# A change to a kernel

A Trainium2 kernel in raw Bass for eight cores. Each change is traced through the code before it is run; then its result is given, and at the end why.

## The inputs

From the reference program:

~~~python
D_MODEL = 1024
BATCH = 1
SEQ = 1024
DEPTH = 1
CHUNK = 64
Q_BLOCK = 128
HEAD_DIM = D_MODEL // 16
N_HEADS_DIFF = D_MODEL // 256
N_HEADS_SB = D_MODEL // 128
DIFF_QK_WIDTH = N_HEADS_DIFF * 2 * HEAD_DIM
DIFF_V_WIDTH = N_HEADS_DIFF * 2 * HEAD_DIM
SB_WIDTH = N_HEADS_SB * HEAD_DIM
N_BRANCHES = 2
IN_WIDTH = 2 * DIFF_QK_WIDTH + DIFF_V_WIDTH + 3 * SB_WIDTH + N_BRANCHES * D_MODEL
D_FF = ((8 * D_MODEL // 3 + 255) // 256) * 256
CONV_WIDTH = 3
N_BUCKETS = 32
MAX_DISTANCE = 128
NORM_EPS = 1e-6
kernel_name = "hybrid_diff_stickbreak_convffn_block"
_drawn_inputs = setup_inputs
def setup_inputs(seed: int = 0) -> dict:
    key = jax.random.key(seed)
    ks = jax.random.split(key, 20)
    f32 = jnp.float32
    nrm = lambda k, shape, s: jax.random.normal(k, shape, f32) * s
    return {
        "x": nrm(ks[0], (BATCH, SEQ, D_MODEL), 1.0),
        "norm_mix_g": 1.0 + nrm(ks[1], (DEPTH, D_MODEL), 0.02),
        "w_in": nrm(ks[2], (DEPTH, D_MODEL, IN_WIDTH), D_MODEL ** -0.5),
        "diff_lambda_q1": nrm(ks[3], (DEPTH, HEAD_DIM), 0.1),
        "diff_lambda_k1": nrm(ks[4], (DEPTH, HEAD_DIM), 0.1),
        "diff_lambda_q2": nrm(ks[5], (DEPTH, HEAD_DIM), 0.1),
        "diff_lambda_k2": nrm(ks[6], (DEPTH, HEAD_DIM), 0.1),
        "diff_subln_g": 1.0 + nrm(ks[7], (DEPTH, 2 * HEAD_DIM), 0.02),
        "rel_bias": nrm(ks[8], (N_BUCKETS, N_HEADS_DIFF), 0.5),
        "w_branch_diff": nrm(ks[9], (DEPTH, DIFF_V_WIDTH, D_MODEL), DIFF_V_WIDTH ** -0.5),
        "w_branch_sb": nrm(ks[10], (DEPTH, SB_WIDTH, D_MODEL), SB_WIDTH ** -0.5),
        "w_out": nrm(ks[11], (DEPTH, D_MODEL, D_MODEL), D_MODEL ** -0.5),
        "norm_ffn_g": 1.0 + nrm(ks[12], (DEPTH, D_MODEL), 0.02),
        "w_ffn_up": nrm(ks[13], (DEPTH, D_MODEL, 2 * D_FF), D_MODEL ** -0.5),
        "ffn_conv_w": nrm(ks[14], (DEPTH, CONV_WIDTH, D_FF), CONV_WIDTH ** -0.5),
        "ffn_conv_b": nrm(ks[15], (DEPTH, D_FF), 0.02),
        "w_ffn_down": nrm(ks[16], (DEPTH, D_FF, D_MODEL), D_FF ** -0.5),
        "norm_final_g": 1.0 + nrm(ks[17], (D_MODEL,), 0.02),
    }
def setup_inputs(seed=0):
    import zlib
    import numpy as np
    out = dict(_drawn_inputs(seed))
    spreads = {}
    factors = {'norm_mix_g': 2.876,
     'diff_lambda_q1': 4.769,
     'diff_lambda_k1': 3.463,
     'diff_lambda_q2': 8.0,
     'diff_subln_g': 6.245,
     'norm_ffn_g': 4.03,
     'ffn_conv_b': 5.586,
     'norm_final_g': 2.871}
    for name, (base, spread) in spreads.items():
        noise = np.random.default_rng([zlib.crc32(name.encode()), seed]).standard_normal(out[name].shape)
        drawn = base * np.exp(spread * noise) if base else spread * noise
        out[name] = __import__('jax').numpy.asarray(drawn.astype(out[name].dtype))
    for name, factor in factors.items():
        out[name] = (out[name] * factor).astype(out[name].dtype)
    return out
~~~

## The kernel

This version passes the check below. Parts that the changes do not touch are left out, as marked.

~~~python
from contextlib import ExitStack
import numpy as np
import concourse.bass as bass
from concourse import mybir
CORES = 8
P = 128
D = 1024
S = 1024
KT = D // P
HD = D // 16
OWN = S // CORES
HALO = 2
Q = OWN + HALO
Q0 = S - Q
# ... lines 15 to 22 left out
WIN = 2 * P
# ... lines 24 to 36 left out
def weight_slots():
    s = []
    def k_blocks(fam, a, b):
        s.extend([("K", fam, i) for i in range(a, b)])
    def v_halves(fam, u):
        s.extend([("V", fam, u, h) for h in range(2)])
# ... lines 43 to 51 stand in the diff
    k_blocks("d", 3, 4)
    one("Q", "d", 3)
    v_halves("d", 1)
    k_blocks("s", 0, 2)
    v_halves("s", 0)
# ... lines 57 to 74 left out
SLOTS = weight_slots()
NS = len(SLOTS)
FIRST_OUT = SLOTS.index(("out", 0))
FIRST_HELD = SLOTS.index(("gate", 2 * KT - HELD))
# ... lines 79 to 85 stand in the diff
    for n in range(NS):
        turn = (n - SHARED) % (RAW_A + RAW_B)
        at.append(n % RAW_A if n < SHARED else (SHARED + turn) % RAW_A if turn < RAW_A else turn)
    for n, b in enumerate(at):
        out.append((b, fills.get(b, 0), last.get(b)))
        fills[b] = fills.get(b, 0) + 1
        last[b] = n
    return out
RAW_AT = raw_places()
def build(nc, t, out):
    ctx = ExitStack()
    def sem(name):
        return ctx.enter_context(nc.semaphore(name))
    def sbuf(stack, name, shape, dtype=f32):
        return stack.enter_context(nc.sbuf_tensor(name, shape, dtype))
    with ctx:
        PS = ctx.enter_context(nc.psum_tensor("PS", [P, 8, 512], f32))
        RA = sbuf(ctx, "RA", [P, RAW_A, 1024])
        WA = sbuf(ctx, "WA", [P, PAIRS, 2, 1024], f32r)
        ident = sbuf(ctx, "ident", [P, P])
        ones = sbuf(ctx, "ones", [P, P])
# ... lines 107 to 116 left out
        keep, g_ffn, g_sub, conv_b, far = (col[n] for n in ("keep", "g_ffn", "g_sub", "conv_b", "far"))
        conv_w = col["conv_w"].rearrange("p (d f) -> p d f", d=3)
        far_h = col["far_h"][0:HROWS, :]
        g_mix = sbuf(ctx, "g_mix", [P, KT])
# ... lines 121 to 126 stand in the diff
        lam = sbuf(ctx, "lam", [P, 1])
        sign = sbuf(ctx, "sign", [P, 1])
        mx2 = sbuf(ctx, "mx2", [P, 2, 2])
        nmax = sbuf(ctx, "nmax", [P, 2])
        esum = sbuf(ctx, "esum", [P, 2])
# ... lines 132 to 139 left out
        HT = sbuf(one, "HT", [P, 2, KT, S], f32r)
        two = ExitStack()
# ... lines 142 to 145 left out
        QZ = sbuf(three, "QZ", [P, 2, NH, HROWS], f32r)
        BT = sbuf(three, "BT", [P, NH, WIN])
        BTH = sbuf(three, "BTH", [HROWS, 2, WIN])
# ... lines 149 to 154 stand in the diff
        three = ExitStack()
        QB = sbuf(three, "QB", [P, NPAIR, 2, 2 * Q], f32r)
        ZC = sbuf(three, "ZC", [P, 4, 2 * Q])
        AB = sbuf(three, "AB", [P, 2, 2 * Q])
        WF = sbuf(three, "WF", [P, 3, 2 * Q])
        SPR = sbuf(three, "SPR", [P, 4, 2, 2 * Q], f32r)
        SU = sbuf(three, "SU", [P, 2, NH * Q])
        three.close()
# ... lines 163 to 170 stand in the diff
        two = ExitStack()
        T2 = sbuf(two, "T2", [P, 2, Q])
        MM = sbuf(two, "MM", [P, KT, Q])
        X1 = sbuf(two, "X1", [P, KT, Q])
# ... lines 175 to 190 left out
        RBW = sbuf(one, "RBW", [P, RAW_B, 1024])
        GD = sbuf(one, "GD", [P, KT, Q])
        GS = sbuf(one, "GS", [P, KT, Q])
# ... lines 194 to 206 stand in the diff
        s_lam, s_lame = sem("st_lambda"), sem("st_lambda_exp")
        s_bt, s_z, s_re = sem("st_bias"), sem("st_zeros"), sem("st_real_rstd")
        p_mm, k_hi = sem("pr_products"), sem("pr_keys_hi")
# ... lines 210 to 238 left out
        def raw(n):
            b = RAW_AT[n][0]
            return RA[:, b, :] if b < RAW_A else RBW[:, b - RAW_A, :]
        def pair(n):
            return WA[:, SPLIT.index(n) % PAIRS]
        def w_loaded(n):
            return raw_ld[RAW_AT[n][0]], 16 * (RAW_AT[n][1] + 1)
        def multiplied(n):
            kind, i = SLOTS[n][0], SLOTS[n][-1]
            if kind == "K":
                return p_mm, group_of[n, 1] + 1
            if kind == "V":
                halves = [m for m in range(n + 1) if SLOTS[m][0] == "V" and SLOTS[m][3] == 0]
                return (p_half, len(halves)) if i == 0 else (p_mm, group_of[n, 3] + 1)
            if kind in ("Q", "gate"):
                return p_mm, group_of[n, 0] + 1
            if kind == "diff_out":
                return p_mm, group_of[n, 1] + 1
# ... lines 257 to 267 stand in the diff
            if n in SPLIT:
                return pair(n).rearrange("p h (k c) -> p h k c", k=k)
            return raw(n).rearrange("p (k c) -> p k c", k=k)
        groups, group_of = [], {}
        turn = 0
        for n, s in enumerate(SLOTS[:FIRST_OUT]):
            if s[0] == "K":
                for c in range(2):
                    group_of[n, c] = len(groups)
                    groups.append(("K", s[1], s[2], c, (turn + c) % 4))
                turn += 2
# ... lines 279 to 285 stand in the diff
                    groups.append(("diff_out", None, 2 * s[1] + c, 0, (turn + c) % 4))
                turn += 2
            elif s[0] in ("Q", "gate"):
                group_of[n, 0] = len(groups)
# ... lines 290 to 294 left out
        def read(g):
            values = groups[g][0] == "V"
            return p_evv if values else p_evd, sum(1 for e in groups[:g + 1] if (e[0] == "V") == values)
        def wait_bank(pe, g):
            before = [e for e in range(g) if groups[e][4] == groups[g][4]]
            if before:
                pe.wait_ge(*read(before[-1]))
        def last_group(*key):
            return max(g for g in range(NG) if groups[g][:len(key)] == key)
        steps = []
        late = []
# ... lines 306 to 313 left out
        def project(n, fill):
            kind = SLOTS[n][0]
            done_or_begun = sum(1 for m in SPLIT if m <= n)
            in_reach = sum(1 for m in SPLIT if m < n + RAW_A)
            his, los = split_to(min(done_or_begun + PAIRS - 1, in_reach, SPLIT.index(LAST_VALUE) + 1))
            steps.extend(his)
            if n == 0:
                steps.extend(los)
                los = []
            parts = 4 if kind in "KV" and n else 1
            for part in range(parts):
                done = list(late)
                late.clear()
                steps.append(("mm", n, part))
                steps.extend([("ev", g) for g in done])
                if fill:
                    steps.extend(fill.pop(0))
                if part == 0:
                    steps.extend(los)
                if n == 0:
                    late.extend([group_of[n, 0], group_of[n, 1]])
                elif kind == "K" and part % 2:
                    late.append(group_of[n, part // 2])
                elif kind == "V" and SLOTS[n][3] == 1:
                    late.append(group_of[n, part])
                elif kind in ("Q", "gate"):
                    late.append(group_of[n, 0])
                elif kind == "diff_out":
# ... lines 342 to 351 left out
        at = {s: [n for n, x in enumerate(SLOTS[:FIRST_OUT]) if x[:2] == s] for s in
              (("K", "d"), ("V", "d"), ("Q", "d"), ("K", "s"), ("V", "s"), ("Q", "s"))}
        n = 0
        def project_to(end, fill=()):
            nonlocal n
            fill = list(fill)
            while n < end:
                project(n, fill)
                n += 1
            for x in fill:
# ... lines 362 to 368 stand in the diff
        project_to(at["Q", "s"][0], diff_pair(1))
        project_to(at["K", "s"][2])
        order = [("sb", s) for s in range(-4, NT + 2)]
# ... lines 372 to 392 left out
        def stream_halves(*more):
            nonlocal n
            first, count = n, len(more) // 2
# ... lines 396 to 435 left out
        def bank(b, w=512):
            return PS[:, b, 0:w]
        def two_banks(b):
            return PS[:, b:b + 2, :].rearrange("p a s -> p (a s)")
# ... lines 440 to 455 left out
        with nc.Block() as block:
            @block.sync
            def _(sp):
                def x_load(k):
                    sp.dma_start(XT[:, k, :], t["xt"][k]).then_inc(x_ld[k], 16)
                def w_load(n):
                    if RAW_AT[n][2] is not None:
                        sp.wait_ge(*raw_free(RAW_AT[n][2]))
# ... lines 464 to 480 stand in the diff
                sp.dma_start(PR[0:HROWS, 1, 0:WIN], t["win_mask_h"]).then_inc(bt_ld, 16)
                for n in range(4, NS):
                    w_load(n)
                    if SLOTS[n] == ("a", 3):
                        sp.wait_ge(b_av, NT)
                        sp.dma_start(GF[:, :], t["norm_final_g"].rearrange("(a n) -> a n", a=1)
                                     .to_broadcast((P, D))).then_inc(gf_ld, 16)
                for c in (1, 0):
                    at = slice(c * 512, (c + 1) * 512)
                    sp.wait_ge(o_y[c], 1)
                    sp.dma_start(out[:, at], ZR[:, at]).then_inc(o_st, 16)
                sp.wait_ge(o_st, 2 * 16)
# ... lines 493 to 499 stand in the diff
                    if i >= PAIRS:
# ... lines 501 to 534 stand in the diff
                        act.wait_ge(p_mm, g + 1)
                        if fam == "d":
                            act.wait_ge(p_sc, 2 * i + part + 1)
                        else:
                            act.wait_ge(d_ex, [6, 6, 12, 12][i])
                        act.activation(KB[i][:, 0, part * 512:(part + 1) * 512], bank(b),
                                       ACT.Copy).then_inc(k_hi, 1)
                    elif kind == "V":
# ... lines 543 to 547 left out
                        for x in range(2):
                            k = 2 * part + x
                            last = act.activation(VB[i][:, k, :], PS[:, b, x * 256:(x + 1) * 256], ACT.Copy,
                                                  scale=rr[:, 2, k:k + 1])
                        last.then_inc(p_evv, 1)
                    elif kind == "Q":
                        act.wait_ge(*read(g))
                        if fam == "d":
                            act.activation(QD[:, i, 0, :], QF[:, i % 2, :], ACT.Copy).then_inc(q_hi, 2)
                        else:
                            act.wait_ge(s_z, 1)
                            for r in range(2):
                                act.activation(QB[64 * r:64 * r + 64, i, 0, r * Q:(r + 1) * Q],
                                               QF[64 * r:64 * r + 64, i % 2, :], ACT.Copy).then_inc(q_hi, 1)
                def score(i, n):
# ... lines 563 to 567 left out
                    act.activation(PR[0:rows, n, :], two_banks(4 + 2 * n)[0:rows, :], ACT.Exp,
                                   bias=nmax[0:rows, n:n + 1],
                                   accum_out=esum[0:rows, n:n + 1]).then_inc(d_ex, 1 if r >= 0 else 2)
                def turn_(i):
                    _, u, r = item(i)
                    if r < 0:
# ... lines 574 to 576 left out
                        act.activation(HS[:, :, :].rearrange("p (a k) c -> p a k c", a=2), halo_cols(MAP),
                                       ACT.Copy).then_inc(d_h2, 1)
# ... lines 579 to 585 left out
                def av(i):
# ... lines 587 to 590 left out
                def subln():
# ... lines 592 to 595 left out
                    for c in range(2):
                        act.activation(SU[:, 1, c * 2 * Q:(c + 1) * 2 * Q], bank(6 + c, 2 * Q), ACT.Ln,
                                       bias=eps[:, 0:1], scale=1.0 / P).then_inc(n_rt, 1)
                    act.wait_ge(n_rt, 2)
                    act.activation(SU[:, 1, :], SU[:, 1, :], ACT.Exp, scale=-0.5).then_inc(n_rc, 1)
                def sb(s):
                    if 0 <= s + 3 < NT and tiles[s + 3][1] < KT - 2:
# ... lines 603 to 606 left out
                        act.activation(ZC[:, x % 4, :], bank(4 + x % 2, 2 * Q), ACT.Copy,
                                       scale=rr[:, 1, tiles[x][1]:tiles[x][1] + 1]).then_inc(b_zc, 1)
# ... lines 609 to 616 left out
                    if 0 <= s + 2 < NT:
                        x = s + 2
                        act.wait_ge(b_e, x + 1)
                        act.activation(AB[:, x % 2, :], AB[:, x % 2, :], ACT.Ln, bias=1.0).then_inc(b_ln, 1)
                def y_last():
                    act.wait_ge(b_av, NT)
                    act.activation(Y[0:64, NH + NPAIR - 1, :], PS[0:64, 7, 0:Q], ACT.Copy).then_inc(b_yl, 1)
                def sigmoid():
                    act.wait_ge(*read(NG - 1))
                    for gates in (GD, GS):
                        act.activation(gates[:, :, :], gates[:, :, :], ACT.Sigmoid).then_inc(m_sg, 1)
                def norm_x(b):
                    act.wait_ge(o_x, b + 1)
                    act.activation(H2[:, b, :], X1[:, b, :], ACT.Copy, scale=g_ffn[:, b:b + 1]).then_inc(r_h, 1)
                    act.activation(X1S[:, b, :], X1[:, b, :], ACT.Square).then_inc(r_sq, 1)
                def norm2():
                    act.preload_act_table_set("natural_log_exp_and_others")
                    act.wait_ge(r_ss, 1)
                    act.activation(RS[:, 0, :], bank(6, Q), ACT.Ln, bias=eps[:, 0:1], scale=1.0 / D).then_inc(r_rt, 1)
                    act.wait_ge(r_rt, 1)
                    act.activation(RS[:, 1, :], RS[:, 0, :], ACT.Exp, scale=-0.5).then_inc(r_rc, 1)
                def conv(f):
# ... lines 639 to 641 left out
                    act.activation(FC[:, f % 2, :], FA[:, f % 2, HALO:Q], ACT.Identity,
                                   scale=conv_w[:, 2, f:f + 1], bias=conv_b[:, f:f + 1]).then_inc(f_c0, 1)
                def gelu(f):
# ... lines 645 to 649 left out
                    act.activation(GH[:, f % 4, 0, :], FP[:, f % 2, :], ACT.Copy).then_inc(f_h, 1)
                def final():
                    act.preload_act_table_set("natural_log_exp_and_others")
                    for c in range(2):
                        act.wait_ge(o_z, c + 1)
                        act.activation(junk[:, :], ZR[:, c * 512:(c + 1) * 512], ACT.Square,
                                       accum_out=ssq[:, c:c + 1]).then_inc(o_sq, 1)
                        act.wait_ge(o_sq, c + 1)
                    act.wait_ge(o_su, 1)
                    act.activation(ssq[:, 3:4], ssq[:, 2:3], ACT.Ln, bias=eps[:, 0:1], scale=1.0 / D).then_inc(o_rt, 1)
                    act.wait_ge(o_rt, 1)
                    act.activation(ssq[:, 0:1], ssq[:, 3:4], ACT.Exp, scale=-0.5).then_inc(o_rs, 1)
                    act.wait_ge(o_rs, 1)
                    act.wait_ge(o_g, 1)
                    act.activation(ZR[:, 512:1024], ZG, ACT.Copy, scale=ssq[:, 0:1]).then_inc(o_y[1], 1)
# ... lines 665 to 691 stand in the diff
                                      ALU.mult).then_inc(s_lam, 1)
# ... lines 693 to 698 stand in the diff
                    dve.scalar_tensor_tensor(lam[:, :], lam_e[:, 0:1], LAMBDA_INIT, lam_e[:, 1:2],
                                             ALU.add, ALU.subtract).then_inc(s_lam, 1)
                    dve.wait_ge(s_lam, 3)
                    dve.tensor_scalar(sign[MAP:2 * MAP, :], lam[MAP:2 * MAP, :], -1.0, None,
                                      ALU.mult).then_inc(s_lam, 1)
                    dve.tensor_scalar(g_sub_s[:, :], g_sub[:, :], 1.0 - LAMBDA_INIT, None, ALU.mult).then_inc(s_lam, 1)
                    dve.wait_ge(bt_ld, 4 * 16)
                    for h in range(NH):
                        dve.scalar_tensor_tensor(BT[:, h, :], BT[:, h, :], far[:, h:h + 1], PR[:, 0, 0:WIN],
                                                 ALU.subtract, ALU.add).then_inc(s_bt, 1)
                    for u in range(2):
                        dve.scalar_tensor_tensor(BTH[:, u, :], BTH[:, u, :], far_h[:, u:u + 1],
                                                 PR[0:HROWS, 1, 0:WIN], ALU.subtract, ALU.add).then_inc(s_bt, 1)
                def ev(g):
                    kind, fam, i, part, b = groups[g]
                    at = slice(part * 512, (part + 1) * 512)
# ... lines 715 to 717 left out
                    if kind == "K":
                        if fam == "d":
                            if g == 0:
                                dve.wait_ge(s_rb, 1)
                            dve.tensor_tensor(bank(b), bank(b), RB[:, at], ALU.mult).then_inc(p_sc, 1)
                        dve.wait_ge(k_hi, sum(1 for e in groups[:g + 1] if e[0] == "K"))
                        dve.tensor_tensor(KB[i][:, 1, at], bank(b), KB[i][:, 0, at].bitcast(f32),
                                          ALU.subtract).then_inc(p_evd, 1)
                    elif kind == "Q":
                        if (fam, i) == ("d", 0):
                            dve.wait_ge(s_rb, 2)
                        dve.scalar_tensor_tensor(QF[:, i % 2, :], bank(b, Q), SCALE, RBQ[:, :],
                                                 ALU.mult, ALU.mult).then_inc(p_evd, 1)
                        if fam == "d":
                            dve.wait_ge(q_hi, 2 * i + 2)
                            dve.tensor_tensor(QD[:, i, 1, :], QF[:, i % 2, :], QD[:, i, 0, :].bitcast(f32),
                                              ALU.subtract).then_inc(q_lo, 1)
# ... lines 735 to 740 left out
                        for r in range(2 if fam == "s" else 0):
                            rows, at = slice(64 * r, 64 * r + 64), slice(r * Q, (r + 1) * Q)
# ... lines 743 to 750 left out
                def score(i, n):
# ... lines 752 to 762 left out
                    for c, (part, bias) in enumerate(((far_z, far_pad), (z[:, S - WIN:], win))):
                        dve.tensor_tensor_reduce(part, part, bias, 1.0, 3 * NEG, ALU.add, ALU.max,
                                                 accum_out=mx2[0:rows, n, c:c + 1]).then_inc(d_m, 1 if r >= 0 else 2)
# ... lines 766 to 791 left out
                def turn_(i):
# ... lines 793 to 811 left out
                def sb(s):
# ... lines 813 to 859 left out
                def merge(i):
                    at = slice(2 * i, 2 * i + 2)
# ... lines 862 to 877 left out
                def read_a(f):
# ... lines 879 to 882 left out
                    dve.tensor_tensor(FA[:, f % 2, :], bank(2 * (f % 2), Q), RS[:, 1, :], ALU.mult).then_inc(f_as, 1)
                def conv(f):
                    a, c = FA[:, f % 2, :], FC[:, f % 2, :]
                    dve.wait_ge(f_c0, f + 1)
                    dve.scalar_tensor_tensor(c, a[:, 1:1 + OWN], conv_w[:, 1, f:f + 1], c,
                                             ALU.mult, ALU.add).then_inc(f_c1, 1)
                    dve.wait_ge(f_c1, f + 1)
                    dve.scalar_tensor_tensor(c, a[:, 0:OWN], conv_w[:, 0, f:f + 1], c,
                                             ALU.mult, ALU.add).then_inc(f_c2, 1)
                def read_b(f):
# ... lines 893 to 895 left out
                    dve.tensor_tensor(FB[:, f % 2, :], bank(2 * (f % 2) + 1, OWN), RS[:, 1, HALO:Q],
                                      ALU.mult).then_inc(f_bs, 1)
                def gelu(f):
# ... lines 899 to 903 left out
                    dve.tensor_tensor(FP[:, f % 2, :], FC[:, f % 2, :], FB[:, f % 2, :], ALU.mult).then_inc(f_p, 1)
                    dve.wait_ge(f_h, f + 1)
                    dve.tensor_tensor(GH[:, f % 4, 1, :], FP[:, f % 2, :], GH[:, f % 4, 0, :].bitcast(f32),
                                      ALU.subtract).then_inc(f_l, 1)
                def rows():
                    dve.wait_ge(x_tr, 2)
                    dve.tensor_copy(XR[:, :], two_banks(6)).then_inc(x_rd, 1)
                def final():
                    dve.wait_ge(gf_ld, 16)
                    dve.wait_ge(x_rd, 1)
                    for c in range(2):
                        at = slice(c * 512, (c + 1) * 512)
                        dve.wait_ge(f_o, c + 1)
                        dve.tensor_tensor(ZR[:, at], bank(4 + c), XR[:, at], ALU.add).then_inc(o_z, 1)
                    dve.wait_ge(o_sq, 2)
                    dve.tensor_tensor(ssq[:, 2:3], ssq[:, 0:1], ssq[:, 1:2], ALU.add).then_inc(o_su, 1)
                    dve.wait_ge(o_rs, 1)
                    dve.scalar_tensor_tensor(ZR[:, 0:512], ZR[:, 0:512], ssq[:, 0:1], GF[:, 0:512],
                                             ALU.mult, ALU.mult).then_inc(o_y[0], 1)
                run = {"ev": ev, "score": score, "turn": turn_, "scales": scales, "bias": bias,
                       "sub_y": sub_y, "sb": sb, "y_last": y_last, "sigmoid": sigmoid,
# ... lines 925 to 931 stand in the diff
            def _(pool):
                pool.memset(ones[:, :], 1.0).then_inc(s_mem, 1)
                pool.memset(eps[:, :], EPS).then_inc(s_mem, 1)
                pool.memset(sign[:, :], 1.0).then_inc(s_mem, 1)
                pool.memset(ident[:, :], 0.0).then_inc(s_mem, 1)
                pool.memset(tri[:, :], 1.0).then_inc(s_mem, 1)
                pool.memset(QZ[:, :, :, :].rearrange("p a h c -> p (a h c)").bitcast(f32), 0.0).then_inc(s_mem, 1)
                pool.wait_ge(s_mem, 6)
                pool.affine_select(out=ident[:, :], in_=ident[:, :], compare_op=ALU.not_equal, fill=1.0,
                                   base=0, pattern=[[-1, P]], channel_multiplier=1).then_inc(s_mem, 1)
# ... lines 942 to 945 left out
                for k in range(KT):
                    pool.tensor_scalar(HQ[:, k, :], XO[:, k, :], g_mix[:, k:k + 1], None, ALU.mult).then_inc(h_q, 1)
# ... lines 948 to 951 left out
                def av(i):
# ... lines 953 to 957 left out
                    pool.tensor_copy(AT[:, :, 0:HALO], HA[:, :, HALO * r:HALO * r + HALO]).then_inc(d_hc, 1)
                def final():
# ... lines 960 to 962 left out
                    pool.tensor_tensor(ZG, ZR[:, 512:1024], GF[:, 512:1024], ALU.mult).then_inc(o_g, 1)
                run = {"zero_q": zero_q, "final": final}
                for step in steps:
                    if step[0] == "turn" and item(step[1])[2] >= 0:
                        av(step[1])
                    elif step[0] in run:
                        run[step[0]](*step[1:])
            @block.tensor
            def _(pe):
# ... lines 972 to 1014 stand in the diff
                    if part == 0:
                        wait_weights(pe, n)
                    if kind == "K":
                        c, kh = divmod(part, 2)
# ... lines 1019 to 1028 left out
                            last.then_inc(p_mm, 1)
                    elif kind == "V":
                        kh = s[3]
                        g = group_of[n, part]
# ... lines 1033 to 1038 stand in the diff
                                for i, j in ((0, 0), (0, 1), (1, 0)):
                                    last = pe.matmul(PS[:, groups[g][4], x * 256:(x + 1) * 256],
                                                     HT[:, j, 4 * kh + k, kt * P:(kt + 1) * P], w[:, i, k, :],
                                                     start=kh == 0 and x == 0 and k == 0 and i == j,
# ... lines 1043 to 1057 left out
                    else:
                        g = group_of[n, 0]
                        w = w_view(n, KT)
                        if (kind, s[1], s[-1]) == ("Q", "d", 0):
                            pe.wait_ge(h_q, KT)
                        wait_bank(pe, g)
                        for k in range(KT):
# ... lines 1065 to 1070 stand in the diff
                        pe.wait_ge(d_hs, u + 1)
                    else:
                        pe.wait_ge(d_t0, 2 * u + r + 1)
                        pe.wait_ge(d_t1, 2 * u + r + 1)
                def score(i, n):
                    rows, u, r = item(i)
                    m = 2 * i + n
                    at = slice(64 * n, 64 * n + 64)
                    if i in (0, 3) and n == 0:
                        pe.wait_ge(q_lo, 2 * (2 * u + 2))
                        pe.wait_ge(*read(last_group("K", "d", 2 * u + 1)))
# ... lines 1082 to 1089 stand in the diff
                            pe.wait_ge(d_y, heads_before(i))
                    for c in range(2):
                        heads = [2 * u + r] if r >= 0 else [2 * u, 2 * u + 1]
                        for h in heads:
# ... lines 1094 to 1107 left out
                def turn_(i):
# ... lines 1109 to 1116 left out
                def av(i):
# ... lines 1118 to 1121 left out
                    pe.wait_ge(*read(last_group("V", "d", u)))
# ... lines 1123 to 1126 left out
                def subln():
# ... lines 1128 to 1132 left out
                def sb(s):
# ... lines 1134 to 1240 left out
                def down(n, f):
                    w = pair(n)
                    wait_weights(pe, n)
                    for c, a, b in ((0, 0, 0), (0, 0, 1), (1, 0, 0), (1, 0, 1), (0, 1, 0), (1, 1, 0)):
                        if c == b == 0:
                            pe.wait_ge((f_h, f_l)[a], f + 1)
                        last = pe.matmul(bank(4 + c), GH[:, f % 4, a, :], w[:, b, c * 512:(c + 1) * 512],
                                         start=f == 0 and a == b, stop=f == NF - 1 and a == 1)
                        if f == NF - 1 and a == 1:
# ... lines 1250 to 1256 stand in the diff
                    if step[0] in run:
                        run[step[0]](*step[1:])
def lay_out_weights(a):
# ... lines 1260 to 1264 left out
    for n, s in enumerate(SLOTS):
        kind = s[0]
# ... lines 1267 to 1274 left out
        elif kind in ("diff_out", "sb_out"):
# ... lines 1276 to 1295 left out
def masks(core):
    first = S - OWN * (core + 1)
    key = np.arange(S)
    row = np.arange(Q0, S)
    pad = np.where(key < first, NEG, 0.0).astype(np.float32)
    strict = np.where((key[:, None] >= row[None, :]) | (key[:, None] < first), NEG, 0.0)
    chunk = np.where((key[None, :] // CHUNK > row[:, None] // CHUNK) | (key[None, :] < first), NEG, 0.0)
    win = chunk[:, S - WIN:].astype(np.float32)
    return {
        "sb_mask": strict[S - WIN:].reshape(2, P, Q).transpose(1, 0, 2).reshape(P, 2 * Q).astype(np.float32),
        "real": (key >= first).astype(np.float32).reshape(KT, P).T,
        "keep": np.full((P, 1), 1.0 if core else 0.0, np.float32),
        "pad": np.broadcast_to(pad[::P], (P, KT)),
        "win_mask": np.ascontiguousarray(win[HALO:]),
        "win_mask_h": halo_rows(np.stack([win[:HALO]] * 2)),
    }
def kernel(**inputs):
# ... lines 1313 to 1315 left out
    index = np.array([[bucket(k - q) for k in range(S - WIN, S)] for q in range(Q0, S)])
# ... lines 1317 to 1329 left out
    small = {
# ... lines 1331 to 1334 left out
        "far": np.broadcast_to(far, (P, NH)),
        "far_h": far_h,
    }
    x = a["x"][0]
# ... lines 1339 to 1345 stand in the diff
        in_maps.append({f"in_{k}": v for k, v in {**shared, **own}.items()})
    nc = bacc.Bacc("TRN2", target_bir_lowering=False, num_devices=CORES)
    tensors = {}
# ... lines 1349 to 1354 left out
~~~

## The check

Each version is built for the chip and then run in the instruction-level simulator with its race detector on. The run must end, and the outputs must be finite and agree with the reference within bounds. A version can fail by a data race, a semaphore race, a deadlock, NaN or inf, wrong values, a read of memory that it has not written, or a refusal by the build. The simulator fills memory that was never written with NaN and refuses most reads of bytes that still belong to an earlier tile.

## Change 1, to the kernel above

~~~diff
--- before.py
+++ after.py
@@ -43,9 +43,8 @@
     def one(*slot):
         s.append(slot)
     k_blocks("d", 0, 2)
+    v_halves("d", 0)
     one("Q", "d", 0)
-    s.append(("V", "d", 0, 0))
-    s.append(("V", "d", 0, 1))
     one("Q", "d", 1)
     k_blocks("d", 2, 3)
     one("Q", "d", 2)
@@ -79,7 +78,8 @@
 LAST_VALUE = SLOTS.index(("V", "s", 1, 1))
 RAW_A, RAW_B, PAIRS = 4, 12, 3
 SHARED = LAST_VALUE + 1
-WARM_UP = 15
+WARM_UP = 14
+EARLY = 2
 SPLIT = [n for n, s in enumerate(SLOTS) if s[0] in ("K", "V", "down")]
 def raw_places():
     at, fills, last, out = [], {}, {}, []
@@ -121,6 +121,7 @@
         g_sub_s = sbuf(ctx, "g_sub_s", [P, 1])
         eps = sbuf(ctx, "eps", [P, 1])
         rr = sbuf(ctx, "rr", [P, 3, KT])
+        xsq = sbuf(ctx, "xsq", [P, KT])
         RBQ = sbuf(ctx, "RBQ", [P, Q])
         lam_s = sbuf(ctx, "lam_s", [P, 2])
         lam_e = sbuf(ctx, "lam_e", [P, 2])
@@ -149,6 +150,7 @@
         RB = sbuf(three, "RB", [P, S])
         PR = sbuf(three, "PR", [P, 2, S])
         AT = sbuf(three, "AT", [P, KT, Q])
+        DG = AT[:, :, 0:P]
         HS = sbuf(three, "HS", [P, KT, 2 * HALO])
         HA = sbuf(three, "HA", [P, KT, 2 * HALO])
         three.close()
@@ -163,8 +165,7 @@
         two.close()
         two = ExitStack()
         XT = sbuf(two, "XT", [P, KT, S])
-        SQX = sbuf(two, "SQX", [P, 2, S])
-        acc = sbuf(two, "acc", [P, S])
+        XRW = sbuf(two, "XRW", [P, 3, D])
         tri = sbuf(two, "tri", [P, P])
         lam_v = sbuf(two, "lam_v", [P, 4, HD])
         two.close()
@@ -194,13 +195,17 @@
         TD = sbuf(one, "TD", [P, KT, Q])
         one.close()
         x_ld = [sem(f"x_loaded{k}") for k in range(KT)]
+        x0_ld = sem("x_second_half_loaded")
+        row_ld = [sem(f"x_rows_loaded{i}") for i in range(3)]
+        e_ld = [sem(f"early_weights_loaded{i}") for i in range(2)]
+        e_hi, e_lo = sem("first_keys_weights_hi"), sem("first_keys_weights_lo")
         g_ld, c_ld, bt_ld = sem("g_mix_loaded"), sem("consts_loaded"), sem("bias_loaded")
         xo_ld, gf_ld = sem("own_x_loaded"), sem("final_g_loaded")
         raw_ld = [sem(f"raw_loaded{i}") for i in range(RAW_A + RAW_B)]
         w_hi, w_lo = sem("weights_hi"), sem("weights_lo")
         p_half, p_sc = sem("pr_half_of_values"), sem("pr_scaled")
         s_mem, s_tri = sem("st_memsets"), sem("st_triangles")
-        s_sq, s_acc, s_sum = sem("st_squares"), sem("st_summed"), sem("st_row_sums")
+        s_sq, s_dg = sem("st_squares"), sem("st_diagonals")
         s_rt, s_rr = sem("st_logarithm"), sem("st_rstd")
         s_bc, s_rb = sem("st_broadcast"), sem("st_rstd_rows")
         h_hi, h_lo, h_q = sem("st_h_hi"), sem("st_h_lo"), sem("st_h_own")
@@ -257,11 +262,13 @@
             if kind == "sb_out":
                 return m_mm, 2 * i + 2
             return {"out": o_mm, "a": f_a, "b": f_b, "down": f_dn}[kind], i + 1
+        def split_done(n):
+            return (e_lo, n + 3) if n < 2 else (w_lo, SPLIT.index(n) - 1)
         def raw_free(n):
-            return (w_lo, SPLIT.index(n) + 1) if n in SPLIT else multiplied(n)
+            return split_done(n) if n in SPLIT else multiplied(n)
         def wait_weights(pe, n):
             if n in SPLIT:
-                pe.wait_ge(w_lo, SPLIT.index(n) + 1)
+                pe.wait_ge(*split_done(n))
             else:
                 pe.wait_ge(*w_loaded(n))
         def w_view(n, k):
@@ -279,7 +286,7 @@
             elif s[0] == "V" and s[3] == 1:
                 for b in range(4):
                     group_of[n, b] = group_of[n - 1, b] = len(groups)
-                    groups.append(("V", s[1], s[2], b, (turn + b) % 4))
+                    groups.append(("V", s[1], s[2], b, 4 + b if s[1:3] == ("d", 0) else (turn + b) % 4))
             elif s[0] == "diff_out":
                 for c in range(2):
                     group_of[n, c] = len(groups)
@@ -362,7 +369,8 @@
                 steps.extend(x)
         project_to(2)
         steps.append(("scales",))
-        project_to(at["V", "d"][0] + 1)
+        project_to(at["V", "d"][0] + 1, [[("rows_rstd",)]])
+        project_to(at["V", "d"][1] + 1)
         steps.append(("bias",))
         project_to(at["K", "d"][2])
         project_to(at["K", "s"][0], [[]] + diff_pair(0))
@@ -464,17 +472,24 @@
                     if RAW_AT[n][0] >= RAW_A and RAW_AT[n][1] == 0:
                         sp.wait_ge(p_mm, LAST_KV)
                     sp.dma_start(raw(n), t["weights"][n]).then_inc(w_loaded(n)[0], 16)
-                x_load(0)
-                w_load(0)
+                def rows_load(k):
+                    if k >= 3:
+                        sp.wait_ge(s_sq, k - 2)
+                    sp.dma_start(XRW[:, k % 3, :], t["x_rows"][k]).then_inc(row_ld[k % 3], 16)
+                sp.dma_start(XT[:, 0, 0:512], t["xt"][0][:, 0:512]).then_inc(x_ld[0], 16)
+                sp.dma_start(XT[:, 0, 512:S], t["xt"][0][:, 512:S]).then_inc(x0_ld, 16)
                 x_load(1)
-                w_load(1)
+                for n in range(2):
+                    sp.dma_start(raw(n)[:, EARLY * P:], t["weights"][n][:, EARLY * P:]).then_inc(w_loaded(n)[0], 16)
                 for k in range(2, KT):
                     x_load(k)
                 w_load(2)
                 w_load(3)
                 sp.dma_start(packed[:, :], t["packed"]).then_inc(c_ld, 16)
+                sp.dma_start(lam_v[:, :, :], t["lambdas"]).then_inc(c_ld, 16)
                 sp.dma_start(XO[:, :, :], t["xt"][:, :, Q0:].rearrange("k p q -> p k q")).then_inc(xo_ld, 16)
-                sp.dma_start(lam_v[:, :, :], t["lambdas"]).then_inc(c_ld, 16)
+                for k in range(KT):
+                    rows_load(k)
                 sp.dma_start(BT[:, :, :], t["rel_win"]).then_inc(bt_ld, 16)
                 sp.dma_start(BTH[:, :, :], t["rel_win_h"]).then_inc(bt_ld, 16)
                 sp.dma_start(PR[:, 0, 0:WIN], t["win_mask"]).then_inc(bt_ld, 16)
@@ -493,7 +508,17 @@
             @block.scalar
             def _(act):
                 act.dma_start(g_mix[:, :], t["norm_mix_g"]).then_inc(g_ld, 16)
+                for n in range(2):
+                    act.dma_start(raw(n)[:, 0:EARLY * P], t["weights"][n][:, 0:EARLY * P]).then_inc(e_ld[n], 16)
                 act.preload_act_table_set("natural_log_exp_and_others")
+                def h_piece(k, at):
+                    act.activation(HT[:, 0, k, at], XT[:, k, at], ACT.Copy, scale=g_mix[:, k:k + 1]).then_inc(h_hi, 1)
+                def early(n):
+                    act.wait_ge(e_ld[n], 16)
+                    act.activation(pair(n)[:, 0, 0:EARLY * P], raw(n)[:, 0:EARLY * P], ACT.Copy).then_inc(e_hi, 1)
+                def rest(n):
+                    act.wait_ge(*w_loaded(n))
+                    act.activation(pair(n)[:, 0, EARLY * P:], raw(n)[:, EARLY * P:], ACT.Copy).then_inc(e_hi, 1)
                 def hi(n):
                     i = SPLIT.index(n)
                     act.wait_ge(*w_loaded(n))
@@ -501,34 +526,37 @@
                         act.wait_ge(*multiplied(SPLIT[i - PAIRS]))
                     act.activation(pair(n)[:, 0, :], raw(n), ACT.Copy).then_inc(w_hi, 1)
                 act.wait_ge(g_ld, 16)
-                for k in range(KT):
+                act.wait_ge(x_ld[0], 16)
+                h_piece(0, slice(0, 512))
+                early(0)
+                act.wait_ge(x0_ld, 16)
+                h_piece(0, slice(512, S))
+                early(1)
+                for k in range(1, KT):
                     act.wait_ge(x_ld[k], 16)
-                    act.activation(HT[:, 0, k, :], XT[:, k, :], ACT.Copy, scale=g_mix[:, k:k + 1]).then_inc(h_hi, 1)
-                    if k < 2:
-                        hi(k)
-                    if k >= 3:
-                        act.wait_ge(s_acc, k - 2)
-                    if k == 0:
-                        act.activation(acc[:, :], XT[:, k, :], ACT.Square).then_inc(s_sq, 1)
-                    else:
-                        act.activation(SQX[:, k % 2, :], XT[:, k, :], ACT.Square).then_inc(s_sq, 1)
+                    h_piece(k, slice(0, S))
+                    if k == 1:
+                        rest(0)
+                        rest(1)
                 hi(SPLIT[2])
                 act.wait_ge(s_tri, 1)
                 act.activation(suffix[:, :], tri[:, :], ACT.Copy).then_inc(s_tri, 1)
                 act.activation(prefix[:, :], tri[:, :], ACT.Copy, scale=-1.0, bias=1.0).then_inc(s_tri, 1)
-                act.wait_ge(s_bc, 1)
-                act.activation(RB[:, :], two_banks(4), ACT.Ln, bias=eps[:, 0:1], scale=1.0 / D).then_inc(s_rt, 1)
-                act.wait_ge(s_rt, 1)
-                act.activation(RB[:, :], RB[:, :], ACT.Exp, scale=-0.5).then_inc(s_rb, 1)
-                act.wait_ge(s_rb, 1)
-                act.activation(RBQ[:, :], RB[:, Q0:S], ACT.Copy).then_inc(s_rb, 1)
                 def scales():
-                    act.wait_ge(s_sum, 1)
-                    act.activation(rr[:, 0, :], bank(7, KT), ACT.Ln, bias=eps[:, 0:1], scale=1.0 / D).then_inc(s_rt, 1)
-                    act.wait_ge(s_rt, 2)
+                    for k in range(KT):
+                        act.wait_ge(row_ld[k % 3], 16 * (k // 3 + 1))
+                        act.activation(XRW[:, k % 3, :], XRW[:, k % 3, :], ACT.Square,
+                                       accum_out=xsq[:, k:k + 1]).then_inc(s_sq, 1)
+                    act.wait_ge(s_sq, KT)
+                    act.activation(rr[:, 0, :], xsq[:, :], ACT.Ln, bias=eps[:, 0:1], scale=1.0 / D).then_inc(s_rt, 1)
+                    act.wait_ge(s_rt, 1)
                     act.activation(rr[:, 1, :], rr[:, 0, :], ACT.Exp, scale=-0.5).then_inc(s_rr, 1)
                     act.wait_ge(s_lam, 2)
                     act.activation(lam_e[:, :], lam_s[:, :], ACT.Exp).then_inc(s_lame, 1)
+                    act.wait_ge(s_bc, 1)
+                    act.activation(RB[:, :], two_banks(6), ACT.Copy).then_inc(s_rb, 1)
+                    act.wait_ge(s_rb, 1)
+                    act.activation(RBQ[:, :], RB[:, Q0:S], ACT.Copy).then_inc(s_rb, 1)
                 def ev(g):
                     kind, fam, i, part, b = groups[g]
                     if kind == "K":
@@ -665,27 +693,33 @@
                 run = {"ev": ev, "score": score, "turn": turn_, "av": av, "subln": subln, "sb": sb, "scales": scales,
                        "y_last": y_last, "sigmoid": sigmoid, "norm_x": norm_x, "norm2": norm2,
                        "conv": conv, "gelu": gelu, "final": final, "hi": hi}
-                for step in steps[PAIRS:]:
+                for step in [x for x in steps if x[0] != "hi" or SPLIT.index(x[1]) > 2]:
                     if step[0] in run:
                         run[step[0]](*step[1:])
             @block.vector
             def _(dve):
+                def h_piece(k, at, count):
+                    dve.wait_ge(h_hi, count)
+                    dve.scalar_tensor_tensor(HT[:, 1, k, at], XT[:, k, at], g_mix[:, k:k + 1],
+                                             HT[:, 0, k, at].bitcast(f32), ALU.mult, ALU.subtract).then_inc(h_lo, 1)
+                def early(n, at, count):
+                    dve.wait_ge(e_hi, count)
+                    dve.tensor_tensor(pair(n)[:, 1, at], raw(n)[:, at], pair(n)[:, 0, at].bitcast(f32),
+                                      ALU.subtract).then_inc(e_lo, 1)
                 def lo(n):
-                    dve.wait_ge(w_hi, SPLIT.index(n) + 1)
+                    dve.wait_ge(w_hi, SPLIT.index(n) - 1)
                     dve.tensor_tensor(pair(n)[:, 1, :], raw(n), pair(n)[:, 0, :].bitcast(f32),
                                       ALU.subtract).then_inc(w_lo, 1)
                 dve.wait_ge(g_ld, 16)
-                for k in range(KT):
-                    dve.wait_ge(h_hi, k + 1)
-                    dve.scalar_tensor_tensor(HT[:, 1, k, :], XT[:, k, :], g_mix[:, k:k + 1],
-                                             HT[:, 0, k, :].bitcast(f32), ALU.mult, ALU.subtract).then_inc(h_lo, 1)
-                    if k < 2:
-                        lo(k)
-                    if k:
-                        dve.wait_ge(s_sq, k + 1)
-                        if k > 1:
-                            dve.wait_ge(s_acc, k - 1)
-                        dve.tensor_tensor(acc[:, :], acc[:, :], SQX[:, k % 2, :], ALU.add).then_inc(s_acc, 1)
+                h_piece(0, slice(0, 512), 1)
+                early(0, slice(0, EARLY * P), 1)
+                h_piece(0, slice(512, S), 2)
+                early(1, slice(0, EARLY * P), 2)
+                for k in range(1, KT):
+                    h_piece(k, slice(0, S), k + 2)
+                    if k == 1:
+                        early(0, slice(EARLY * P, D), 3)
+                        early(1, slice(EARLY * P, D), 4)
                 def scales():
                     dve.wait_ge(c_ld, 2 * 16)
                     dve.tensor_tensor(lam_v[:, 0:4:2, :], lam_v[:, 0:4:2, :], lam_v[:, 1:4:2, :],
@@ -693,6 +727,10 @@
                     dve.wait_ge(s_lam, 1)
                     dve.tensor_reduce(lam_s[:, :], lam_v[:, 0:4:2, :], AX.X, ALU.add).then_inc(s_lam, 1)
                     dve.wait_ge(s_rr, 1)
+                    dve.wait_ge(s_mem, 7)
+                    dve.tensor_tensor(DG, ident[:, :].rearrange("p (a c) -> p a c", a=1).to_broadcast((P, KT, P)),
+                                      rr[:, 1, :].rearrange("p (k a) -> p k a", a=1).to_broadcast((P, KT, P)),
+                                      ALU.mult).then_inc(s_dg, 1)
                     dve.tensor_tensor(rr[:, 2, :], rr[:, 1, :], real, ALU.mult).then_inc(s_re, 1)
                 def bias():
                     dve.wait_ge(s_lame, 1)
@@ -925,7 +963,7 @@
                        "merge": merge, "add_x": add_x, "norm2": norm2,
                        "read_a": read_a, "conv": conv, "read_b": read_b, "gelu": gelu, "rows": rows,
                        "final": final, "lo": lo}
-                for step in [x for x in steps if x[0] != "lo" or SPLIT.index(x[1]) >= 2]:
+                for step in [x for x in steps if x[0] != "lo" or SPLIT.index(x[1]) > 1]:
                     if step[0] in run:
                         run[step[0]](*step[1:])
             @block.gpsimd
@@ -972,43 +1010,37 @@
                 pe.wait_ge(s_mem, 1)
                 for _ in range(WARM_UP):
                     pe.matmul(bank(4, P), ones[:, :], ones[:, :], start=True, stop=True)
-                def scales_on_rows():
-                    pe.wait_ge(s_acc, KT - 1)
+                def rows_rstd():
+                    pe.wait_ge(s_dg, 1)
                     for c in range(2):
-                        last = pe.matmul(bank(4 + c), ones[:, :], acc[:, c * 512:(c + 1) * 512],
-                                         start=True, stop=True)
+                        last = pe.matmul(bank(6 + c), ones[:, :], DG[:, 4 * c:4 * c + 4, :], start=True, stop=True)
                     last.then_inc(s_bc, 1)
-                def scales_by_key():
-                    for k in range(KT):
-                        last = pe.matmul(PS[:, 7, k:k + 1], acc[:, k * P:(k + 1) * P], ones[:, 0:1],
-                                         start=True, stop=True)
-                    last.then_inc(s_sum, 1)
                 def first_keys(n, k):
-                    if n == 0:
-                        pe.wait_ge(h_lo, k + 1)
-                    if k == 0:
-                        wait_weights(pe, n)
                     w = w_view(n, KT)
                     for c in range(2):
-                        for i, j in ((0, 0), (0, 1), (1, 0)):
+                        h_at = k + 2 if k else c + 1
+                        for i, j in ((0, 0), (1, 0), (0, 1)):
+                            if (i, j) == (0, 0):
+                                pe.wait_ge(h_hi, h_at)
+                                if k in (0, EARLY):
+                                    pe.wait_ge(e_hi, n + 1 + (2 if k else 0))
+                            elif i:
+                                if k in (0, EARLY):
+                                    pe.wait_ge(e_lo, n + 1 + (2 if k else 0))
+                            else:
+                                pe.wait_ge(h_lo, h_at)
                             last = pe.matmul(bank(groups[2 * n + c][4]), w[:, i, k, :],
                                              HT[:, j, k, c * 512:(c + 1) * 512],
-                                             start=k == 0 and i == j, stop=k == KT - 1 and i == 1)
+                                             start=k == 0 and i == j, stop=k == KT - 1 and j == 1)
                         if k == KT - 1:
                             last.then_inc(p_mm, 1)
                 def mm(n, part):
                     s = SLOTS[n]
                     kind = s[0]
                     if n == 0:
-                        for j in range(KT + 2):
-                            if j >= 2:
-                                first_keys(1, j - 2)
-                            if j == KT - 1:
-                                scales_on_rows()
-                            if j == KT:
-                                scales_by_key()
-                            if j < KT:
-                                first_keys(0, j)
+                        for k in range(KT):
+                            first_keys(0, k)
+                            first_keys(1, k)
                         return
                     if n == 1:
                         return
@@ -1033,6 +1065,8 @@
                         w = w_view(n, 4)
                         if kh == 0:
                             wait_bank(pe, g)
+                            if (s[1], s[2], part) == ("d", 0, 2):
+                                pe.wait_ge(s_rb, 1)
                         for x in range(2):
                             kt = 2 * part + x
                             for k in range(4):
@@ -1065,6 +1099,7 @@
                             last = pe.matmul(bank(groups[g][4], Q), w[:, k, :], HQ[:, k, :],
                                              start=k == 0, stop=k == KT - 1)
                         last.then_inc(p_mm, 1)
+                at_v0 = SLOTS.index(("V", "d", 0, 1))
                 def wait_turned(i):
                     _, u, r = item(i)
                     if r < 0:
@@ -1082,8 +1117,7 @@
                     if i and n == 0:
                         wait_turned(i - 1)
                     if i == 0 and n == 0:
-                        pe.wait_ge(s_rb, 1)
-                        pe.wait_ge(s_rr, 1)
+                        pe.wait_ge(*read(group_of[at_v0, 3]))
                     if n == 1 and i:
                         pe.wait_ge(d_ex, m - 1)
                         if heads_before(i):
@@ -1250,7 +1284,7 @@
                             last.then_inc(f_o, 1)
                     if f < NF - 1:
                         last.then_inc(f_dn, 1)
-                run = {"mm": mm, "score": score, "turn": turn_, "av": av, "subln": subln, "sb": sb,
+                run = {"mm": mm, "rows_rstd": rows_rstd, "score": score, "turn": turn_, "av": av, "subln": subln, "sb": sb,
                        "sb_out": sb_out, "out": out_, "norm2": norm2, "a": up_a, "b": up_b, "rows": rows,
                        "down": down}
                 for step in steps:
@@ -1339,7 +1373,8 @@
     in_maps = []
     for c in range(CORES):
         rotated = np.roll(x, S - OWN * (c + 1), axis=0)
-        own = {"xt": np.ascontiguousarray(rotated.T).reshape(KT, P, S), **masks(c)}
+        own = {"xt": np.ascontiguousarray(rotated.T).reshape(KT, P, S),
+               "x_rows": np.ascontiguousarray(rotated).reshape(KT, P, D), **masks(c)}
         parts = {**small, **own}
         own["packed"] = np.concatenate([parts[name] for name, _ in PACK], axis=1)
         own = {k: v for k, v in own.items() if k not in dict(PACK)}
~~~

### Trace

1. The hunks in order.
 - Slots: `v_halves("d", 0)` moves ahead of `("Q","d",0)`.
 - Constants: `WARM_UP` is 14 and `EARLY` is 2.
 - SBUF: new `xsq`, alias `DG = AT[:, :, 0:P]`, and `XRW` in place of `SQX` and `acc`.
 - Semaphores: `x0_ld`, `row_ld`, `e_ld`, `e_hi`, `e_lo` and `s_dg` are added; `s_acc` and `s_sum` go.
 - `split_done` moves slots 0 and 1 to `e_lo` and shifts `w_lo` by two.
 - V of d0 uses banks 4 to 7.
 - Steps: `rows_rstd` is added as a fill, and `project_to` is split.
 - SP: x[0] loads in halves, weights 0 and 1 partly, and row loads are added.
 - ACT: new `h_piece`, `early` and `rest`; the RB computation moves from the prologue into `scales()`.
 - DVE: a matching prologue; `scales()` builds `DG`.
 - PE: `rows_rstd`, new `first_keys` waits, an `s_rb` wait before V part 2, and a changed score wait.
 - Host: `x_rows`.

2. Slots. n=0 is K d0, n=1 is K d1, n=2 and 3 are V d0, n=4 and 5 are Q. SPLIT starts 0,1,2,3. Raw places 0 to 3 hold n=0..3, and n=4 refills place 0 after `raw_free(0)` = `(e_lo, 3)`. DVE increments `e_lo` for early(0), early(1), rest of 0, rest of 1, giving 1,2,3,4. Value 3 means all of slot 0 has been consumed and value 4 all of slot 1. This agrees with `(e_lo, n + 3)`.

3. `w_hi` and `w_lo`. `hi(SPLIT[2])` is the first increment, and `lo` waits `SPLIT.index(n) - 1` = 1. Index 3 waits 2. The ACT filter keeps indices above 2 and the DVE filter indices above 1, so each runs once. The counts match.

4. `h_hi` values: halves of k=0 give 1 and 2, then k gives k+2, ending at 9. DVE waits 1, 2, then `k + 2`. PE uses `k + 2 if k else c + 1`: for k=0 this is 1 and 2, for k=4 it is 6, for k=7 it is 9. `e_hi` at PE is n+1 for k=0 and n+3 for k=2; columns 0 to 255 are k=0,1 at 128 each, so `EARLY` = 2 is the right boundary. ACT emits early(0), early(1), rest(0), rest(1), the same order. The flags `start=k == 0 and i == j` fall on (0,0) first, and `stop` falls on j == 1, the last pair. The opening products can complete.

5. Could the prologue itself block? ACT waits for `x_ld[0]`, `e_ld[0]`, `x0_ld`, `e_ld[1]`, then for each x load, and for the weights at k=1. SP issues all of these before any semaphore wait; its first wait is in `rows_load(3)`, on `s_sq` 1, after all x loads, n=2 and 3, packed, lambdas and XO. Nothing blocks here. PE increments `p_mm` to 4.

6. Space. The old `SQX` plus `acc` take 8192 + 4096 = 12288 bytes; `XRW` takes 3*1024*4 = 12288. `tri` and `lam_v` keep their offsets. `xsq` adds 32 bytes. No pressure arises from this stack.

7. Where does the reciprocal root of the rows become available now? In the old ACT prologue, before the step loop, ACT waited `s_bc` and wrote `RB`, incrementing `s_rb`. That block is removed. In the new text the only increments of `s_rb` shown are in ACT `scales()`:
`act.wait_ge(s_bc, 1)` then `act.activation(RB[:, :], two_banks(6), ACT.Copy).then_inc(s_rb, 1)`.
`s_bc` comes from PE `rows_rstd`, which waits `s_dg`; `s_dg` comes from DVE `scales()`. The question is who waits on `s_rb` before reaching the step `("scales",)`.

8. The step list by hand. `project(0)`: min(1+3-1=3, in reach 4) = 3, so hi 0..2, lo 0..2, then `("mm", 0, 0)`, and `late.extend([group_of[n, 0], group_of[n, 1]])` gives late = [0, 1].
`project(1)`: kind K and n is 1, so parts = 4; it adds hi(3) first. Part 0: `done = list(late)` = [0,1]; steps gain mm(1,0), ev(0), ev(1), then lo(3). Part 1: mm(1,1), late = [2]. Part 2: mm(1,2), ev(2). Part 3: mm(1,3), late = [3].
Only then does `project_to(2)` return and `steps.append(("scales",))` run. So ev(0), ev(1) and ev(2) stand ahead of scales on every engine that walks the list.

9. DVE walks it. After the prologue: lo for index 2 (needs `w_hi` 1, given), then ev(0). Group 0 is ("K","d",0,0,0). The code reads `if g == 0:` `dve.wait_ge(s_rb, 1)`. Nothing has incremented `s_rb`. DVE stops here and cannot reach its own `scales()`, so `s_lam`, `s_dg` and `s_re` are never raised by it.

10. ACT walks it. hi(3) waits `multiplied(0)` = `(p_mm, 2)`, met by step 4. ev(0) waits `p_mm` 1, met, then for fam "d" `act.wait_ge(p_sc, 2 * i + part + 1)` = 1. The increment of `p_sc` is the DVE in-place scaling of the bank, which follows the blocked wait of step 9. ACT stops in ev(0), also ahead of `scales()`, so the row squares, `s_rr` and `s_rb` never happen.

11. PE walks it. mm(0,0) finishes. mm(1, part) returns at once because `if n == 1: return`. Then V d0 part 0: it writes bank 4, so the groups in 0 to 3 do not hold it, but its weights are `split_done(2)` = `(w_lo, 1)`, available. Next comes `rows_rstd`: `pe.wait_ge(s_dg, 1)`, raised only in DVE `scales()`. PE stops.
SP sits at row 3, waiting on `s_sq` 1, which only ACT `scales()` raises. All queues now wait within one cycle: DVE ev(0) on `s_rb`, whose producer is ACT behind ev(0), itself waiting on DVE; and even past that, `s_bc` needs PE, which needs DVE.

12. Could another order break the cycle? Each engine executes its printed program in order, and a semaphore wait blocks its queue. The Trainium skill's PSUM page calls the ScalarE and VectorE queues strict FIFO. The fill `[[("rows_rstd",)]]` does not help, because its `s_dg` wait depends on DVE having passed ev(0). The lines left out between the helpers (306 to 313, 342 to 351, 372 to 435) are not touched by the change; the printed `steps.extend([("ev", g) for g in done])` and the printed append of scales fix the relative order.

13. Does something fail earlier? `VB` is never written, since no ev completes, so the aliasing of `XRW` with the later tensors is not exercised. `DG`, `xsq` and the scale matmul are not reached at run time. Their operands at build: `ones` and `DG` are both f32 in SBUF, and the output is one bank of 512 columns per matmul, with 4*128 moving elements. DVE `ident` and `rr` both start at partition 0. These look legal. Row loads 0 to 2 land in `XRW`, whose bytes held `SQX` and `acc` before and have no prologue user now. Weights 0 and 1 are loaded in disjoint column ranges with separate semaphores.

14. Weighing. The prologue counts agree, the new loads are ordered, and no refusal is visible. The circular wait of steps 8 to 11 holds on every schedule: the row scales moved behind evacuations of the first keys that themselves need those scales. A forecast of a stall follows, with DVE and ACT both inside ev(0). The remaining doubt is whether the build objects first to some new access-pattern shape.

Verdict before the run: it deadlocks (chance of passing: 4 in 100).

### Result

The version deadlocked.

~~~text
DeadlockException: Deadlock detected!
simulate(): machine quiescent with 51 timeline(s) still parked — deadlock:
  core 0 I-1199: parked on SemWait { wait: SyncWait { sync_type: semaphore, id: 148, ant_name: Some("st_rstd_rows"), wait_mode: sem_ge_imm, wait_value: Some(1), wait_reg: None }, receive_overhead_ns: 7 }
  core 0 I-2502: parked on SemWait { wait: SyncWait { sync_type: semaphore, id: 176, ant_name: Some("d_halo_sum"), wait_mode: sem_ge_imm, wait_value: Some(1), wait_reg: None }, receive_overhead_ns: 35 }
  core 0 I-2737: parked on SemWait { wait: SyncWait { sync_type: semaphore, id: 144, ant_name: Some("st_diagonals"), wait_mode: sem_ge_imm, wait_value: Some(1), wait_reg: None }, receive_overhead_ns: 29 }
[cut]
~~~

## Trying a fix

Steps 8 to 11 hold: I-1199 on `st_rstd_rows` is the `s_rb` wait of DVE `ev(0)`, and I-2737 on `st_diagonals` is PE `rows_rstd`. The message is cut. `scales` must precede the step that emits `ev(0)`; `project(1)` emits it, so it belongs directly before that.

~~~diff
--- before.py
+++ after.py
@@ -368,6 +368,7 @@
             for x in fill:
                 steps.extend(x)
+        project_to(1)
+        steps.append(("scales",))
         project_to(2)
-        steps.append(("scales",))
         project_to(at["V", "d"][0] + 1, [[("rows_rstd",)]])
         project_to(at["V", "d"][1] + 1)
~~~

ACT and DVE now run `scales` before `ev(0)`. DVE has already run `lo(2)`, so PE passes V part 0 in bank 4 and reaches `rows_rstd`; its `s_bc` releases ACT, and `s_rb` then releases DVE. The squares in `XRW` also end before any key evacuation. `hi(3)` and `lo(3)` come later, but nothing in `scales` needs them. The remaining risks are left-out waits and the sharing of `AT` bytes by `DG`, neither exercised so far. Chance of passing: 84 in 100.

The patched version passed the check.

The run confirms that the cycle is gone and that the waits, space and values behind it hold in the simulator; the patched version was not run on a chip. The patch cures the fault: both increments of `s_rb` now stand ahead of `ev(0)` on ACT, and so does the DVE step that raises `s_dg`. PE's `rows_rstd` is still later in the list, but nothing that PE runs before it waits for an evacuation. The row loads, `rows_rstd` and the early weights stay. It gives up one freedom: ACT's `hi(3)`, which needs nothing of `scales`, now queues behind it.

## Why change 1 failed

Each engine runs its printed list in order and a wait holds its queue, so no producer of a count may need, directly or through other engines, a step that stands behind the wait on it. Before the change the ACT prologue filled `RB` ahead of the step list, fed by `scales_on_rows` within slot 0's `mm`. The hang guide of the Trainium skill names unsatisfiable semaphore waits as a cause, so a chip would hang too (not run).

The trace in hindsight. The forecast was right. Step 8 decided it, by writing out the list up to `("scales",)`; steps 9 and 10 closed the cycle. One sentence of step 11 says too much: not all queues wait within one cycle. As parked, the cycle is DVE `ev(0)` and ACT `ev(0)`; PE at `rows_rstd` and SP at row 3 wait behind it, though `s_rb` also needs PE's `s_bc`, and step 11 does not trace Pool. Step 5 also errs in a detail: SP does not issue all of the loads that ACT waits for. ACT itself issues the two on `e_ld`, ahead of its waits, so the finding that the prologue does not block stands. The message confirms the DVE wait of step 9 and the PE wait of step 11; ACT's wait on `p_sc` rests on the printed code alone. The build doubt of steps 13 and 14 is settled for this checker, since simulation began. The aliasing and `DG`, which step 13 found not exercised, were reached in the patched version, and it passed.

To carry over. When a value's computation moves from an engine's prologue into a scheduled step, write out the step list, deferred steps such as `late` included, and follow each wait on that value back through its producers on every engine. The chain must never need a step that its engine holds behind that same wait, or behind another wait that depends on it, as ACT's on `p_sc` did. A producer on another engine may stand later in the list, as `rows_rstd` does.
